# A change to a kernel

A Trainium2 kernel in raw Bass. Each change is traced through the code before it is run; then its result is given, and at the end why.

## The inputs

From the reference program:

~~~python
D_MODEL = 1024
BATCH = 1
SEQ = 256
DEPTH = 2
DEC_BATCH = 8
DEC_SEQ = 1
PAST_LEN = 1024
PAGE_SIZE = 128
PLE_DIM = 256
SSD_EXPAND = 2
SSD_D_INNER = SSD_EXPAND * D_MODEL
SSD_HEADDIM = 64
SSD_HEADS = SSD_D_INNER // SSD_HEADDIM
SSD_GROUPS = 4
SSD_HPG = SSD_HEADS // SSD_GROUPS
SSD_STATE = 128
SSD_CONV = 4
SSD_CHUNK = 128
SSD_CONV_DIM = SSD_D_INNER + 2 * SSD_GROUPS * SSD_STATE
SSD_IN_DIM = SSD_D_INNER + SSD_CONV_DIM + SSD_HEADS
NSA_HEADS = 16
NSA_KV_HEADS = 4
NSA_REP = NSA_HEADS // NSA_KV_HEADS
NSA_HEAD_DIM = D_MODEL // NSA_HEADS
NSA_BLOCK = 64
NSA_TOP_BLOCKS = 16
NSA_WINDOW = 512
NSA_QBLK = 16
NSA_KV_SLOTS = 4
NSA_IN_DIM = NSA_HEADS * NSA_HEAD_DIM + 6 * NSA_KV_HEADS * NSA_HEAD_DIM + 3 * NSA_HEADS
N_EXPERTS = 16
N_EXPERT_GROUPS = 4
EXPERTS_PER_GROUP = N_EXPERTS // N_EXPERT_GROUPS
MOE_TOP_K = 2
D_FF_EXPERT = 512
N_SSD_LAYERS = (DEPTH + 1) // 2
N_NSA_LAYERS = DEPTH // 2
DEEPNORM_ALPHA = (2.0 * DEPTH) ** 0.25
LN_EPS = 1e-5
~~~

The reference program's inputs, by name, type and shape:

~~~text
x_prompt: float32 [1, 256, 1024]
x_sample: float32 [8, 1, 1024]
state_ssm: float32 [1, 8, 32, 64, 128]
state_conv: float32 [1, 8, 3, 3072]
cache_kv: float32 [1, 80, 128, 4, 4, 64]
cache_win: float32 [1, 8, 512, 2, 4, 64]
page_table: int32 [8, 8]
p_prompt: float32 [2, 1, 256, 256]
p_sample: float32 [2, 8, 1, 256]
ssd_w_in: float32 [1, 1024, 5152]
ssd_conv_w: float32 [1, 4, 3072]
ssd_conv_b: float32 [1, 3072]
ssd_dt_bias: float32 [1, 32]
ssd_a_log: float32 [1, 32]
ssd_d: float32 [1, 32]
ssd_norm_g: float32 [1, 2048]
ssd_w_out: float32 [1, 2048, 1024]
nsa_w_in: float32 [1, 1024, 2608]
nsa_pos_w: float32 [1, 2, 64, 4]
nsa_w_out: float32 [1, 1024, 1024]
ln1_g: float32 [2, 1024]
ln1_b: float32 [2, 1024]
ln2_g: float32 [2, 1024]
ln2_b: float32 [2, 1024]
router_w: float32 [1024, 16]
router_bias: float32 [16]
moe_w_gate: float32 [2, 16, 1024, 512]
moe_w_up: float32 [2, 16, 1024, 512]
moe_w_down: float32 [2, 16, 512, 1024]
ple_proj: float32 [2, 256, 1024]
ple_gate: float32 [2, 1024, 1024]
~~~

## The kernel

This version passes the check below. Parts that the changes do not touch are left out, as marked.

~~~python
from contextlib import ExitStack
import numpy as np
import concourse.bass as bass
from concourse import mybir
F32 = mybir.dt.float32
I32 = mybir.dt.int32
ALU = mybir.AluOpType
ACT = mybir.ActivationFunctionType
AX = mybir.AxisListType
P = 128
D = 1024
KD = D // P
SEQ = 256
DB = 8
T = SEQ + DB
QT = SEQ // P
DI, HD, NH, NG, NS, NCONV = 2048, 64, 32, 4, 128, 4
CD = DI + 2 * NG * NS
JX = DI // P
JC = CD // P
AH, AKV, REP, BLK, WIN, PAST, PAGE = 16, 4, 4, 64, 512, 1024, 128
NPG = PAST // PAGE
NBP = PAST // BLK
# ... lines 24 to 26 left out
CH = 4096
# ... lines 28 to 30 left out
class Chain:
    def __init__(self, sem):
        self.sem, self.n = sem, 0
    def __call__(self, eng, ins):
        self.n += 1
        ins.then_inc(self.sem, 1)
        eng.wait_ge(self.sem, self.n)
def trunk(nc, I, O):
    root = ExitStack()
    with root:
        def sem(name):
            return root.enter_context(nc.semaphore(name))
# ... lines 43 to 46 left out
        ident = keep("ident", [P, P])
# ... lines 48 to 55 left out
        wb = keep("pos_softmax", [P, 4, BLK])
        wst = keep("pos_stat", [P, 4])
        kcd = keep("cmp_dec", [P, 4, DB, NBP])
        ptab = keep("page_table", [1, DB * NPG], I32)
        iotaT, tokid = keep("token_numbers", [P, T]), keep("token_ids", [P, 3])
        dve_step, act_step, pool_step = (Chain(sem(n)) for n in ("dve_step", "act_step", "pool_step"))
        ld_const, ld_u = sem("ld_const"), [sem(f"ld_unit{n}") for n in range(8)]
        ld_chunk = [sem("ld_chunk0"), sem("ld_chunk1")]
        chunk_count = [0, 0]
        stored = sem("stored")
        n_stored = [0]
        chunk = [ring[:, 1, c * CH:(c + 1) * CH] for c in range(3)]
        def load_chunk(sp, c, src):
            sp.dma_start(chunk[c][:, 0:src.shape[1]], src).then_inc(ld_chunk[c], 16)
        def store(eng, dst, src):
            n_stored[0] += 16
            eng.dma_start(dst, src).then_inc(stored, 16)
        proj_done, proj_taken = sem("proj_done"), sem("proj_taken")
        x_rows = [nc.dram_tensor(f"x_rows{L}", [T, D], F32, kind="Internal").ap() for L in range(2)]
        def load_unit(sp, L, n, dst):
# ... lines 76 to 82 stand in the diff
            return sp.value_load(ptab[0:1, i:i + 1], min_val=0, max_val=I["cmp_pages"].shape[0] - 1)
        def load_cmp(sp, b):
# ... lines 85 to 90 stand in the diff
        router_sems = [sem("r_" + n) for n in ("log", "sig", "turn", "gate", "rank", "slots", "xtr", "xtok", "idx", "tok", "rows", "got", "over", "row0", "row1")]
        ple_sems = [sem("e_" + n) for n in ("ld", "done", "sig", "out", "proj", "pre")]
        moe_sems = [sem("m_" + n) for n in ("gather", "packed", "gate_up", "silu", "hid", "turned", "ht", "down", "ys", "scatter", "acc")]
        over_sems = [[sem(f"over{L}_{n}") for n in ("ld", "dve", "pe", "act")] for L in range(2)]
# ... lines 95 to 98 left out
        with ExitStack() as ssd:
# ... lines 100 to 108 left out
            with ExitStack() as st:
# ... lines 110 to 118 left out
                NT = JC + 1
                taken = lambda m: 2 * (m + 1)
                nchunk = (NT + 3) // 4
                with nc.Block() as block:
                    @block.sync
                    def _(sp):
                        sp.dma_start(xT[:], I["xT"].rearrange("(k p) t -> p k t", p=P)).then_inc(ld_x, 16)
                        for c in range(nchunk):
# ... lines 127 to 129 left out
                            if c == 0:
                                for dst, name in ((convp[:], "conv_params"), (taps[:, :, 0:3, :], "conv_state"),
# ... lines 132 to 135 left out
                                    sp.dma_start(dst, I[name]).then_inc(ld_const, 16)
                                sp.dma_start(wb[:], I["pos_w"]).then_inc(ld_pos, 16)
                                sp.dma_start(ptab[:], I["page_table"]).then_inc(ld_pos, 16)
# ... lines 139 to 145 left out
                    def _(pe):
                        pe.wait_ge(ld_x, 16)
                        for m in range(NT):
# ... lines 149 to 153 left out
                            M = P if m < NT - 1 else NH
                            wc = chunk[s][:, 0:KD * (512 if m < NT - 1 else NH)].rearrange("p (k n) -> p k n", k=KD)
# ... lines 156 to 209 left out
            with ExitStack() as st:
# ... lines 211 to 246 left out
                with nc.Block() as block:
# ... lines 248 to 316 left out
                    def _(pe):
                        tr = nc.tensor.transpose
# ... lines 319 to 501 left out
            with ExitStack() as st:
# ... lines 503 to 505 left out
                o_done, o_taken, d0, t0 = proj_done, proj_taken, JC + 1, 2 * JC + 1
                base = [c * 16 for c in chunk_count]
                with nc.Block() as block:
# ... lines 509 to 524 left out
                    def _(pe):
# ... lines 526 to 531 left out
                        for m in range(KD):
# ... lines 533 to 537 left out
                            wc = chunk[c % 2].rearrange("p (k n) -> p k n", k=JX)
# ... lines 539 to 597 left out
        CAP = 64
        def tail(L, out=None):
            ld_p, e_done, e_sig, e_out, e_proj, e_pre = ple_sems
# ... lines 601 to 605 left out
            with ExitStack() as st:
# ... lines 607 to 655 left out
                with nc.Block() as block:
                    @block.sync
                    def _(sp):
                        sp.dma_start(pT, I["pT"][L].rearrange("(k p) t -> p k t", p=P)).then_inc(ld_p, 16)
                        sp.dma_start(wple, I["ple_proj"][L].rearrange("p (k n) -> p k n", k=2)).then_inc(ld_p, 16)
# ... lines 661 to 672 left out
                        def over_load(e):
                            sp.wait_ge(o_dve, NDV * e + 1)
                            for w, name in enumerate(("moe_w_gate", "moe_w_up", "moe_w_down")):
                                src = I[name][bass.ds(NE * L + e, 1)].rearrange("a p n -> (a p) n")
# ... lines 677 to 679 left out
                        sp.wait_ge(down_done, n1 + NP2)
                        overflow(sp, over_load)
                        if L == 0:
                            load_cmp(sp, 0)
# ... lines 684 to 692 stand in the diff
                                store(sp, out[:, m:m + 2, :], xT[:, m:m + 2, :])
                    @block.tensor
                    def _(pe):
                        tr, mm = nc.tensor.transpose, nc.tensor.matmul
# ... lines 697 to 776 left out
                        def turn(i):
                            pe.wait_ge(hid_ok, n1 + i + 1)
                            if i >= 1:
                                pe.wait_ge(acc_ok, n8 + 8 * (i - 1) + 5)
                            for f in range(NF):
                                last = tr(ob[0][:, f * P:(f + 1) * P], hid[:, f * P:(f + 1) * P], ident[:])
                            last.then_inc(turned, 1)
# ... lines 784 to 839 left out
                        for m in range(KD):
# ... lines 841 to 845 left out
                            wc = unit(n).rearrange("p (k n) -> p k n", k=KD)
# ... lines 847 to 852 left out
                    def _(act):
                        A_ = nc.scalar.activation
# ... lines 855 to 919 left out
                    def _(dve):
# ... lines 921 to 933 left out
                        i1 = V.tensor_tensor(e4, si, sj, ALU.is_equal)
# ... lines 935 to 960 left out
                        for q0, q1, n in ((0, 2, P), (2, 3, DB)):
                            pk = hb[0][0:n, q0 * NE:q1 * NE].rearrange("p (q e) -> p q e", e=NE)
                            i1 = V.tensor_tensor(slot[0:n, q0:q1, :], pk, insel[0:n, q0:q1, :], ALU.mult)
# ... lines 964 to 969 left out
                        def slot_gates(i, n, bank):
                            V.tensor_copy(idxi[:, i:i + n], bank[:, 0:17 * n].rearrange("p (i c) -> p i c", c=17)[:, :, 0]).then_inc(r_tok, 1)
                            V.tensor_copy(idxf[:, i:i + n], bank[:, 0:17 * n].rearrange("p (i c) -> p i c", c=17)[:, :, 0])
                            for h in range(2):
                                r, c = slice(64 * h, 64 * h + 64), 1 + 2 * i + h
                                src = bank[r, c:c + 1] if n == 1 else bank[r, 3:3 + 19 * n].rearrange("p (i c) -> p i c", c=19)[:, :, h]
                                i1 = V.tensor_copy(gcol[r, i:i + n], src)
                            dve_step(dve, i1)
                        onehot(0, 2)
                        for q0, q1, n in ((0, 2, P), (2, 3, DB)):
                            pk = hb[0][0:n, q0 * NE:q1 * NE].rearrange("p (q e) -> p q e", e=NE)
                            i1 = V.tensor_scalar(gover[0:n, q0:q1, :], pk, CAP + 0.5, None, ALU.is_gt)
# ... lines 982 to 992 left out
                        def add(i):
                            for d in range(KD):
# ... lines 995 to 997 left out
                                V.tensor_tensor(acc[:, d, :], acc[:, d, :], sc_bank[d % 4][:, 0:T], ALU.add).then_inc(acc_ok, 1)
                        for i in range(NP2):
# ... lines 1000 to 1006 left out
                            else:
                                dve.wait_ge(r_idx, 2 * L + 2)
                                slot_gates(1, NP2 - 1, ob[1])
                                for j in range(NP2):
                                    i1 = scatter_gates(j)
                                i1.then_inc(r_tok, 1)
# ... lines 1013 to 1015 left out
                        def over_add(e):
                            dve.wait_ge(o_dve, NDV * e + 1)
                            V.tensor_scalar(gox, gto[:], ident[0:NE, bass.ds(e, 1)], None, ALU.mult).then_inc(o_dve, 1)
# ... lines 1019 to 1023 left out
                            for d in range(KD):
                                dve.wait_ge(o_pe, NPE * e + NF + d + 2)
                                V.tensor_tensor(acc[:, d, :], acc[:, d, :], ob[0][:, 0:T], ALU.add).then_inc(o_dve, 1)
                        dve.wait_ge(acc_ok, n8 + 8 * NP2)
                        overflow(dve, over_add, zero_row, lambda: dve.wait_ge(o_dve, 1 + NDV * NE))
                        V.memset(cmax[:], 0.0).then_inc(r_over, 1)
                        ln_b.dve(dve)
                        for m in range(KD):
# ... lines 1032 to 1037 stand in the diff
                return nsa.enter_context(nc.sbuf_tensor(name, shape, dt))
            qT = sb("q_T", [P, KD, T])
            kvT = sb("kv_T", [P, KVT, T])
            oT = sb("o_T", [P, KD, T])
# ... lines 1042 to 1052 left out
            pc = sb("cmp_probs", [P, QT, AH, 4])
            pst = sb("cmp_stat", [P, QT, AH])
            pct = sb("cmp_probs_T", [4 * AH, SEQ])
# ... lines 1056 to 1063 left out
            ss, sw = sb("s_sel", [P, PAST + 1]), sb("s_win", [P, WIN + 1])
            sc, pcn, nb, tmp = sb("s_cmp", [P, NBP]), sb("p_cmp", [P, NBP]), sb("block_bias", [P, NBP]), sb("imp_tmp", [P, NBP])
            nmx, sums, rcp, ex_ = sb("d_negmax", [P, 3]), sb("d_sum", [P, 3]), sb("d_rcp", [P, 3]), sb("excluded", [P, 2])
            pnd = sb("p_new_diag", [P, 2, DB])
            ptd = sb("d_probs_T", [P, 12, P])
            k18 = sb("d_small_keys", [P, 2, DB, 2 + NBP])
            pcd, pnt = sb("d_pcmp_T", [NBP, P]), sb("d_pnew_T", [DB, 2, P])
            ctmp = ss[:, 0:4 * SEQ].rearrange("p (a t) -> p a t", a=4)
            qbd = chunk[2][:, 0:2 * DB * 144].rearrange("p (a c) -> p a c", a=2)
            od = chunk[2][:, 2 * DB * 144:2 * DB * 144 + 512]
# ... lines 1074 to 1088 stand in the diff
                sem("u_" + n) for n in ("score", "soft", "exp", "wgt", "scaled", "tr", "pts", "pv", "ot"))
            k18_ok, gl_ok, s_small, s_half, imp_in, imp_ok, imp_read, win_read, to_exp, exped, p_ok, t_ok, t_taken, o_head, o_turned = (
                sem("d_" + n) for n in ("k18", "gl", "s_small", "s_half", "imp_in", "imp", "imp_read", "win_read", "to_exp", "exped", "p", "t", "tk",
                                        "o_head", "o_turned"))
# ... lines 1093 to 1096 left out
            def load_kv(sp, j):
                s = KV_SLOT[j]
                for g in range(4):
                    if j < 4:
                        b, table, first = 2 * g + j % 2, "ksel_pages", 4 * (j // 2)
                    elif j < 6:
                        sp.dma_start(kv_buf[s][:, g * 1024:(g + 1) * 1024].rearrange("p (c t) -> p c t", c=2), I["kwin"][2 * g + j - 4]).then_inc(ld_kv[s], 16)
                        continue
                    elif (j - 6) % 3 == 2:
                        sp.dma_start(kv_buf[s][:, g * 1024:(g + 1) * 1024].rearrange("p (a c) -> p a c", a=4), I["vwin"][2 * g + (j - 6) // 3]).then_inc(ld_kv[s], 16)
                        continue
                    else:
                        b, table, first = 2 * g + (j - 6) // 3, "vsel_pages", 4 * ((j - 6) % 3)
                    pages = [page_number(sp, b * NPG + first + q) for q in range(4)]
                    for q in range(4):
                        src = I[table][bass.ds(pages[q], 1)].rearrange("a p c -> (a p) c")
                        sp.dma_start(kv_buf[s][:, (4 * g + q) * 256:(4 * g + q + 1) * 256], src).then_inc(ld_kv[s], 16)
# ... lines 1114 to 1119 stand in the diff
                    for b in range(3, DB):
                        sp.wait_ge(c_used, b - 2)
                        load_cmp(sp, b)
                    for j in range(3):
                        sp.wait_ge(c_used, 6 + j)
                        load_kv(sp, j)
                    sp.wait_ge(tile_done, d0 + 20)
                    load_kv(sp, 3)
                    sp.wait_ge(tile_done, d0 + 21)
# ... lines 1129 to 1149 stand in the diff
                        nc.gpsimd.tensor_scalar(s[:, 0:P], s[:, 0:P], wgt[:, u % 6, 0:1], None, ALU.mult).then_inc(scaled, 1)
                        nc.gpsimd.tensor_scalar(s[:, P:3 * P], s[:, P:3 * P], wgt[:, u % 6, 1:2], None, ALU.mult).then_inc(scaled, 1)
                @block.tensor
                def _(pe):
                    tr, mm = nc.tensor.transpose, nc.tensor.matmul
                    for m in range(NT):
                        c, s = m // 4, (m // 4) % 2
                        if m % 4 == 0:
                            pe.wait_ge(ld_chunk[s], n_base[s] + 16 * (c // 2 + 1))
                        if m >= 8:
                            pe.wait_ge(tile_taken, t0 + m - 7)
                        M = P if m < NT - 1 else 3 * AH
                        wc = chunk[s][:, 0:KD * (512 if m < NT - 1 else M)].rearrange("p (k n) -> p k n", k=KD)
# ... lines 1163 to 1165 left out
                    def score(pair):
                        i, kt = pair // 2, (K_WIN if pair % 2 else K_SEL) + pair // 8
                        if pair:
                            pe.wait_ge(soft_done, 4 * pair)
# ... lines 1170 to 1175 left out
                    def turn(u):
                        pe.wait_ge(scaled, 2 * u + 2)
                        if u >= 2:
                            pe.wait_ge(pts_ok, u - 1)
                        elif u == 0:
                            pe.wait_ge(vtok_ok, 2)
                        for a in range(3):
                            last = tr(pt[2 + u % 2][:, a * P:(a + 1) * P], sbuf[:, u % 6, a * P:(a + 1) * P], ident[:])
                        last.then_inc(tr_ok, 1)
                    def values(pair):
                        i, v = pair // 2, pair % 2
                        ob = pt[4 + i % 2]
                        if v == 0:
                            if i == 0:
                                pe.wait_ge(pct_ok, 3)
                            if i >= 2:
                                pe.wait_ge(ot_ok, i - 1)
                            mm(ob[:, 0:SEQ], vci[:, i, :], pct[:], start=True, stop=False, skip_group_check=True)
                        pe.wait_ge(pts_ok, 2 * pair + 2)
# ... lines 1195 to 1198 left out
                            vw = slice(v * 256 + (2 * (i // 4) + half) * 64, v * 256 + (2 * (i // 4) + half) * 64 + 64)
                            mm(ob[64 * half:64 * half + 64, P:SEQ], vtok[:, 1, vw], pts[:, half, SEQ:3 * P], start=False, stop=v == 1,
                               skip_group_check=True).then_inc(pv_ok, 1)
                    def dec_keys(j):
# ... lines 1203 to 1209 stand in the diff
                            for g in range(4):
                                q0 = (2 * g + t) * P + 32 * g
                                last = mm(dp[a][32 * g:32 * g + 32, :], qbd[:, p, q0:q0 + 32], k5[:, g, :, p, :], start=t == 0 and p == 0, stop=t == 1 and p == 1)
                        last.then_inc(kv_used, 1)
                    def dec_small():
                        pe.wait_ge(s_half, 1)
                        pe.wait_ge(k18_ok, 1)
                        for t in range(2):
                            for p in range(2):
                                for g in range(4):
                                    q0 = (2 * g + t) * P + 32 * g
                                    mm(dp[0][32 * g:32 * g + 32, 0:2 + NBP], qbd[:, p, q0:q0 + 32], k18[:, p, 2 * g + t, :], start=t == 0 and p == 0, stop=t == 1 and p == 1)
                        pe.wait_ge(gl_ok, 1)
                        mm(dp[0][:, 18:21], gl[:].rearrange("k b h -> k (b h)"), gsel[:], start=True, stop=True).then_inc(s_small, 1)
                    def dec_importance():
                        pe.wait_ge(imp_in, 1)
                        mm(dp[0][:, 32:32 + NBP], g4[:], pcn[:], start=True, stop=True).then_inc(imp_ok, 1)
                    def dec_window(j):
                        t, s = j - 4, KV_SLOT[j]
                        if j == 4:
                            pe.wait_ge(s_half, 2)
                        pe.wait_ge(ld_kv[s], kv_landed(j))
                        k4 = kv_buf[s].rearrange("p (g c t) -> p g c t", g=4, c=2)
                        for p in range(2):
                            for g in range(4):
                                q0 = (2 * g + t) * P + 32 * g
                                last = mm(dp[1][32 * g:32 * g + 32, :], qbd[:, p, q0:q0 + 32], k4[:, g, p, :], start=t == 0 and p == 0, stop=t == 1 and p == 1)
                        last.then_inc(kv_used, 1)
                    def turn_cmp_values(n):
                        if n == 0:
                            pe.wait_ge(imp_read, 1)
                        elif n == 1:
                            pe.wait_ge(win_read, 1)
                        else:
                            pe.wait_ge(t_taken, n - 1)
                        for b in range(2):
                            for p in range(2):
                                last = tr(dp[n % 2][0:NBP, (2 * b + p) * P:(2 * b + p + 1) * P], kcd[:, 2 + p, 2 * n + b, :], ident[:])
# ... lines 1248 to 1255 stand in the diff
                    def turn_small():
                        pe.wait_ge(t_taken, 6)
                        tr(dp[1][0:NBP, 0:P], sc[:], ident[:])
                        tr(dp[1][0:DB, P:2 * P], pnd[:, 0, :], ident[:])
                        tr(dp[1][0:DB, 2 * P:3 * P], pnd[:, 1, :], ident[:]).then_inc(t_ok, 1)
                    def dec_values(j):
                        t, r, s = (j - 6) // 3, (j - 6) % 3, KV_SLOT[j]
                        o = [dp[0][32 * g:32 * g + 32, t * 256:(t + 1) * 256] for g in range(4)]
                        if j == 6:
                            pe.wait_ge(t_taken, 8)
# ... lines 1266 to 1276 left out
                        last.then_inc(kv_used, 1)
# ... lines 1278 to 1305 left out
                    for i in range(KD):
                        if i == 4:
                            pe.wait_ge(vnew_ok, 1)
                        last = tr((pt[5], dp[1])[i // 4][0:64, (i % 4) * P:(i % 4 + 1) * P], vx[:, i * 64:(i + 1) * 64], ident[:])
                    last.then_inc(pre_tr, 1)
                    for pair in range(NU // 2):
                        if pair + 2 < NU // 2:
# ... lines 1313 to 1340 stand in the diff
                        if pair >= 1:
                            values(pair - 1)
                        if 12 <= pair <= 14:
                            dec_values(2 * pair - 17)
                        turn(2 * pair + 1)
# ... lines 1346 to 1348 left out
                def _(act):
                    A_ = nc.scalar.activation
                    for m in range(NT):
                        act.wait_ge(tile_done, d0 + m + 1)
                        if m < KD:
                            A_(qT[:, m, :], pb[m % 8][:, 0:T], ACT.Copy, scale=QS).then_inc(tile_taken, 1)
                        elif m < NT - 1:
                            A_(kvT[:, m - KD, :], pb[m % 8][:, 0:T], ACT.Copy).then_inc(tile_taken, 1)
                        else:
                            A_(gT_[:], pb[m % 8][0:3 * AH, 0:T], ACT.Sigmoid).then_inc(tile_taken, 1)
                        c = (m + 1) // 4 + 1
                        if (m + 1) % 4 == 0 and 2 <= c < nchunk:
                            load_chunk(act, c % 2, I["nsa_w_in"][c] if c < nchunk - 1 else I["nsa_w_gates"])
                    def exps(u):
                        act.wait_ge(soft_done, 2 * u + 2)
                        if u >= 6:
                            act.wait_ge(wgt_ok, u - 5)
# ... lines 1366 to 1381 stand in the diff
                        act.wait_ge(pre_tr, q + 1)
                        A_(vtok[:, q, :], pt[2 + q][:], ACT.Copy).then_inc(vtok_ok, 1)
                    act.wait_ge(cexp_in, 1)
                    A_(pc[:], pc[:], ACT.Exp).then_inc(cexp, 1)
                    exps(2)
                    exps(3)
# ... lines 1388 to 1408 stand in the diff
                @block.vector
# ... lines 1410 to 1427 stand in the diff
                    for p in range(2):
                        for half in range(2):
                            r = slice(64 * half, 64 * half + 64)
                            i1 = V.tensor_copy(qbd[r, p, :].rearrange("q (b c) -> q b c", c=144)[:, :, 8 * p + 4 * half:8 * p + 4 * half + 4],
                                               qT[r, 4 * p:4 * p + 4, SEQ:T].rearrange("q r b -> q b r"))
                    i1.then_inc(q_ok, 1)
                    dve.wait_ge(tile_taken, t0 + KD + 4)
                    for a in range(4):
                        i1 = V.tensor_tensor(ctmp[:, a, :].rearrange("p (n l) -> p n l", l=BLK), kvT[:, a, 0:SEQ].rearrange("p (n l) -> p n l", l=BLK),
                                             wb[:, a:a + 1, :].to_broadcast([P, 4, BLK]), ALU.mult)
                    dve_step(dve, i1)
                    V.tensor_reduce(kc[:].rearrange("p a n -> p (a n)"), ctmp[:].rearrange("p a (n l) -> p (a n) l", l=BLK), AX.X, ALU.add).then_inc(kc_ok, 1)
                    dve.wait_ge(kc_ok, 1)
                    for p in range(2):
                        for half in range(2):
                            r, base = slice(64 * half, 64 * half + 64), 288 * p + 16 * half
                            V.tensor_copy(kcx[r, p, half, :], kc[r, p, :])
                            i1 = V.tensor_copy(vx[r, base:base + 272].rearrange("q (r c) -> q r c", c=68)[:, :, 0:4],
                                               kc[r, 2 + p:3 + p, :].to_broadcast([64, 4, 4]))
                    i1.then_inc(kc_ok, 1)
                    compress(DB - 1)
                    dve.wait_ge(ld_nc, 16 * 11)
                    def soft(u):
# ... lines 1451 to 1456 left out
                        V.tensor_reduce(nm[:, u % 6, 0:1], s[:, 0:P], AX.X, ALU.max, negate=True).then_inc(soft_done, 1)
                        V.tensor_reduce(nm[:, u % 6, 1:2], s[:, P:3 * P], AX.X, ALU.max, negate=True).then_inc(soft_done, 1)
# ... lines 1459 to 1468 left out
                    def take_half(a):
                        dve.wait_ge(kv_used, 2 * a + 2)
                        V.tensor_tensor(ss[:, a * 512:(a + 1) * 512], dp[a][:], biasd[:, a * 512:(a + 1) * 512], ALU.add).then_inc(s_half, 1)
                    def cmp_scores():
# ... lines 1473 to 1477 left out
                        V.tensor_reduce(nmx[:, 0:1], sc[:], AX.X, ALU.max, negate=True).then_inc(to_exp, 1)
                    def cmp_probs():
                        dve.wait_ge(exped, 1)
                        dve_step(dve, V.reciprocal(rcp[:, 0:1], sums[:, 0:1]))
                        V.tensor_scalar(pcn[:], sc[:], rcp[:, 0:1], None, ALU.mult).then_inc(imp_in, 1)
                        dve.wait_ge(imp_in, 1)
                        V.tensor_scalar(sc[:], pcn[:], gd[:, 0:1], None, ALU.mult).then_inc(p_ok, 1)
                    def exclude():
                        dve.wait_ge(imp_ok, 1)
                        V.tensor_copy(tmp[:], dp[0][:, 32:32 + NBP]).then_inc(imp_read, 1)
                        dve.wait_ge(imp_read, 1)
                        dve_step(dve, V.tensor_reduce(ex_[:, 0:1], tmp[:, 1:NBP], AX.X, ALU.min))
                        dve_step(dve, V.tensor_scalar(nb[:], tmp[:], ex_[:, 0:1], None, ALU.is_equal))
                        dve_step(dve, V.tensor_tensor(nb[:], nb[:], idx[:], ALU.mult))
                        dve_step(dve, V.tensor_reduce(ex_[:, 1:2], nb[:, 1:NBP], AX.X, ALU.max))
                        dve_step(dve, V.tensor_scalar(nb[:], idx[:], ex_[:, 1:2], NEG, ALU.is_equal, ALU.mult))
                        s3 = ss[:, 0:PAST].rearrange("p (n l) -> p n l", l=BLK)
                        dve_step(dve, V.tensor_tensor(s3, s3, nb[:].unsqueeze(2).to_broadcast([P, NBP, BLK]), ALU.add))
                        V.tensor_reduce(nmx[:, 1:2], ss[:], AX.X, ALU.max, negate=True).then_inc(to_exp, 1)
                    def window_scores():
                        dve.wait_ge(kv_used, 6)
# ... lines 1499 to 1507 stand in the diff
                        V.tensor_scalar(pnd[:, v - 1, :], mb[:], x[:, x.shape[1] - 1:x.shape[1]], None, ALU.mult).then_inc(p_ok, 1)
                    soft(0)
                    soft(1)
                    dve.wait_ge(pre_tr, 3)
                    V.tensor_copy(gtok[:], dp[0][:, 0:96].rearrange("p (q c) -> p q c", q=QT)).then_inc(gtok_ok, 1)
                    dve.wait_ge(pre_tr, 4)
                    V.tensor_copy(vnew[:], dp[1][0:DB, :]).then_inc(vnew_ok, 1)
# ... lines 1515 to 1522 left out
                    V.tensor_tensor(f(pc), f(pc), bc, ALU.subtract).then_inc(cexp_in, 1)
# ... lines 1524 to 1530 left out
                    dve.wait_ge(gtok_ok, 1)
                    dve_step(dve, V.tensor_tensor(pst[:], pst[:], g3[:, :, :, 0], ALU.mult))
                    V.tensor_tensor(f(pc), f(pc), bc, ALU.mult).then_inc(pc_ok, 1)
# ... lines 1534 to 1536 left out
                    V.tensor_copy(vci[:, 0:4, :], pt[5][0:64, :].rearrange("p (i m) -> p i m", i=4)).then_inc(pct_ok, 1)
                    V.tensor_copy(vci[:, 4:8, :], dp[1][0:64, :].rearrange("p (i m) -> p i m", i=4)).then_inc(pct_ok, 1)
                    for u in range(NU):
                        if u + 4 < NU:
# ... lines 1541 to 1547 stand in the diff
                            for p in range(2):
                                V.tensor_copy(k18[:, p, :, 0:1], kvT[:, K_SEL + p, SEQ:T].unsqueeze(2))
                                V.tensor_copy(k18[:, p, :, 1:2], kvT[:, K_WIN + p, SEQ:T].unsqueeze(2))
                                i1 = V.tensor_copy(k18[:, p, :, 2:2 + NBP], kcd[:, p, :, :])
# ... lines 1552 to 1569 stand in the diff
                            V.tensor_copy(pnt[:], dp[1][0:DB, P:3 * P].rearrange("p (a c) -> p a c", a=2)).then_inc(t_taken, 1)
                        if u >= 7 and (u - 7) % 4 == 0:
                            out_tile((u - 7) // 4)
                    out_tile(KD - 1)
                    dve.wait_ge(o_turned, 1)
                    for p in range(2):
                        for half in range(2):
                            for t in range(2):
                                r, h0 = slice(64 * half, 64 * half + 64), 8 * p + 4 * half
                                V.tensor_copy(oT[r, 4 * p:4 * p + 4, SEQ:T].rearrange("q r (g t) -> q t g r", t=2)[:, t],
                                              dp[1][r, (2 * t + p) * P:(2 * t + p + 1) * P].rearrange("q (g x h) -> q x g h", x=2, h=AH)[:, t, :, h0:h0 + 4])
            chunk_count[0] += (nchunk + 1) // 2
# ... lines 1582 to 1597 stand in the diff
                @block.vector
                def _(dve):
                    for m in range(KD):
                        dve.wait_ge(o_done, d0 + m + 1)
# ... lines 1602 to 1610 stand in the diff
            def _(sp):
                sp.wait_ge(stored, n_stored[0])
def consts():
    c = {}
    r = np.arange(P)
    c["ident"] = np.eye(P, dtype=np.float32)
# ... lines 1617 to 1644 left out
def kernel(x_prompt, x_sample, state_ssm, state_conv, cache_kv, cache_win, page_table, p_prompt, p_sample,
# ... lines 1646 to 1694 left out
    I = {n: nc.dram_tensor("in_" + n, a.shape, mybir.dt.from_np(a.dtype), kind="ExternalInput").ap() for n, a in ins.items()}
# ... lines 1696 to 1709 left out
~~~

## The check

Each version is built for the chip and then run in the instruction-level simulator with its race detector on. The run must end, and the outputs must be finite and agree with the reference within bounds. A version can fail by a data race, a semaphore race, a deadlock, NaN or inf, wrong values, a read of memory that it has not written, or a refusal by the build. The simulator fills memory that was never written with NaN and refuses most reads of bytes that still belong to an earlier tile.

## Change 1, to the kernel above

~~~diff
--- before.py
+++ after.py
@@ -76,7 +76,7 @@
             i, r = n // 6, n % 6
             src = I[("moe_w_gate", "moe_w_up", "moe_w_down")[r // 2]][NE * L + 2 * i + r % 2] if i < NE // 2 else I["ple_gate"][2 * L + r]
             sp.dma_start(dst, src).then_inc(ld_u[n % 8], 16)
-        ld_cmp = [sem(f"ld_cmp{n}") for n in range(3)]
+        ld_cmp, c_used = [sem(f"ld_cmp{n}") for n in range(3)], sem("c_used")
         cmp_slot = lambda b: (b + 2) % 3
         cmp_buffer = lambda b: ring[:, 0, cmp_slot(b) * CH:(cmp_slot(b) + 1) * CH].rearrange("p (n c t) -> p n c t", n=NPG, c=4)
         def page_number(sp, i):
@@ -85,6 +85,12 @@
             pages = [page_number(sp, b * NPG + n) for n in range(NPG)]
             for n in range(NPG):
                 sp.dma_start(cmp_buffer(b)[:, n], I["cmp_pages"][bass.ds(pages[n], 1)].rearrange("a p c t -> (a p) c t")).then_inc(ld_cmp[cmp_slot(b)], 16)
+        def cmp_multiply(eng, b, a):
+            x = cmp_buffer(b)[:, :, a, :].rearrange("p n (c l) -> p n c l", l=BLK)
+            return eng.tensor_tensor(x, x, wb[:, a:a + 1, :].unsqueeze(1).to_broadcast([P, NPG, 2, BLK]), ALU.mult)
+        def cmp_sum(eng, b, a):
+            x = cmp_buffer(b)[:, :, a, :].rearrange("p n (c l) -> p n c l", l=BLK)
+            return eng.tensor_reduce(kcd[:, a, b, :].rearrange("p (n c) -> p n c", c=2), x, AX.X, ALU.add)
         def unit_value(L, n):
             return 16 * (L * (7 if n % 8 < 2 else 6) + n // 8 + 1)
         ln_sems = [sem("ln_" + n) for n in ("mean", "cent", "sq", "var", "sqrt", "norm", "out")]
@@ -684,9 +690,8 @@
                             sp.wait_ge(ln_sems[0], 2 * L + 2)
                             for c in range(2):
                                 load_chunk(sp, c, I["nsa_w_in"][c])
-                            for c in range(2):
-                                sp.wait_ge(e_done, 4 * c + 4)
-                                load_cmp(sp, 1 + c)
+                            sp.wait_ge(e_done, 4)
+                            load_cmp(sp, 1)
                         if out is not None:
                             for m in range(0, KD, 2):
                                 sp.wait_ge(e_out, KD * L + m + 2)
@@ -1032,6 +1037,16 @@
                             dve.wait_ge(e_sig, KD * L + m + 1)
                             dve_step(dve, V.tensor_tensor(sgm[:, m % 2, :], sgm[:, m % 2, :], ple[:, m, :], ALU.mult))
                             V.tensor_tensor(xT[:, m, :], sgm[:, m % 2, :], acc[:, m, :], ALU.add).then_inc(e_out, 1)
+                            if L == 0 and m < 4:
+                                if m == 0:
+                                    dve.wait_ge(ld_cmp[cmp_slot(0)], 16 * NPG)
+                                i1 = cmp_multiply(V, 0, m)
+                                if m == 3:
+                                    dve_step(dve, i1)
+                            elif L == 0:
+                                i1 = cmp_sum(V, 0, m - 4)
+                                if m == 7:
+                                    i1.then_inc(c_used, 1)
         tail(0)
         with ExitStack() as nsa:
             def sb(name, shape, dt=F32):
@@ -1074,15 +1089,16 @@
             pb = [nsa.enter_context(nc.psum_tensor(f"na{i}", [P, 512], F32)) for i in range(8)]
             pt, dp = pb[0:6], pb[6:8]
             kv_buf = [ring[:, 0, n * CH:(n + 1) * CH] for n in range(3)] + chunk[0:2]
-            KV_SLOT = (1, 2, 0, 3, 4, 1, 2, 0, 3, 1, 2, 0)
+            KV_SLOT = (1, 2, 0, 3, 4, 1, 2, 0, 3, 4, 1, 2)
             kv_dmas = lambda j: 4 if j in (4, 5, 8, 11) else 16
             kv_landed = lambda j: sum(16 * kv_dmas(m) for m in range(j + 1) if KV_SLOT[m] == KV_SLOT[j])
             tile_done, tile_taken, d0, t0 = proj_done, proj_taken, JC + 1 + KD, 2 * JC + 1 + KD
             NT = KD + KVT + 1
             nchunk = (NT + 3) // 4
             n_base = [16 * c for c in chunk_count]
-            c_used = sem("c_used")
+            c_mult = sem("c_mult")
             ld_kv, kv_used, q_zero, q_ok, ld_nc = [sem(f"d_ldkv{n}") for n in range(5)], sem("d_kv_used"), sem("d_q_zero"), sem("d_q_ok"), sem("n_ld")
+            ld_wo = sem("n_ld_wo")
             kc_ok, pre_tr, vtok_ok, gtok_ok, vnew_ok, csc, cexp_in, cexp, pc_ok, pc_tr, pct_ok = (
                 sem("h_" + n) for n in ("kc", "pre_tr", "vtok", "gtok", "vnew", "csc", "cexp_in", "cexp", "pc", "pc_tr", "pct"))
             score_done, soft_done, ex_done, wgt_ok, scaled, tr_ok, pts_ok, pv_ok, ot_ok = (
@@ -1114,6 +1130,7 @@
             with nc.Block() as block:
                 @block.sync
                 def _(sp):
+                    load_cmp(sp, 2)
                     for dst, n in ((dm, "dist_masked"), (cbias, "cmp_bias"), (cmask, "cmp_mask"), (biasd, "bias_dec"), (biasw, "bias_win"), (cbd, "bias_cmp"),
                                    (g4, "same_group"), (idx, "block_idx"), (mb, "batch_mask"), (gmask, "gate_mask"), (gsel, "gate_sel")):
                         sp.dma_start(dst[:], I[n]).then_inc(ld_nc, 16)
@@ -1129,21 +1146,23 @@
                     load_kv(sp, 4)
                     sp.wait_ge(tile_taken, t0 + NT)
                     store(sp, O["kv"], kvT[:])
-                    for j in range(5, 9):
+                    for j in range(5, 12):
                         sp.wait_ge(kv_used, j - 4)
                         load_kv(sp, j)
-                    for j in range(9, 12):
-                        sp.wait_ge(kv_used, j - 3)
-                        load_kv(sp, j)
-                    load_chunk(sp, 1, I["nsa_w_out"][1])
+                    sp.wait_ge(kv_used, 8)
+                    sp.dma_start(kv_buf[0], I["nsa_w_out"][0]).then_inc(ld_wo, 16)
                     sp.wait_ge(kv_used, 9)
-                    load_chunk(sp, 0, I["nsa_w_out"][0])
-                    for n in (1, 2, 0):
-                        sp.wait_ge(kv_used, 12 if n == 0 else 9 + n)
+                    sp.dma_start(kv_buf[3], I["nsa_w_out"][1]).then_inc(ld_wo, 16)
+                    for n in (1, 2):
+                        sp.wait_ge(kv_used, 10 + n)
                         load_unit(sp, 1, n, kv_buf[n])
                 @block.gpsimd
                 def _(pool):
                     nc.gpsimd.memset(qbd, 0.0).then_inc(q_zero, 1)
+                    for b in range(1, DB):
+                        pool.wait_ge(ld_cmp[cmp_slot(b)], 16 * NPG * (b // 3 + 1))
+                        for a in range(2, 4):
+                            cmp_multiply(nc.gpsimd, b, a).then_inc(c_mult, 1)
                     for u in range(NU):
                         pool.wait_ge(wgt_ok, u + 1)
                         s = sbuf[:, u % 6, :]
@@ -1203,7 +1222,9 @@
                         t, a, s = j % 2, j // 2, KV_SLOT[j]
                         if j == 0:
                             pe.wait_ge(q_ok, 1)
-                            pe.wait_ge(pct_ok, 2)
+                            pe.wait_ge(gtok_ok, 1)
+                        if j == 1:
+                            pe.wait_ge(pct_ok, 3)
                         pe.wait_ge(ld_kv[s], kv_landed(j))
                         k5 = kv_buf[s].rearrange("p (g q c t) -> p g q c t", g=4, q=4, c=2)
                         for p in range(2):
@@ -1248,8 +1269,8 @@
                         last.then_inc(t_ok, 1)
                     def turn_probs(n):
                         pe.wait_ge(t_taken, n + 3)
-                        pe.wait_ge(p_ok, 2 if n < 2 else 3)
-                        x = ss[:, n * 512:(n + 1) * 512] if n < 2 else sw[:, 0:WIN]
+                        pe.wait_ge(p_ok, 2 if n == 0 else 3)
+                        x = ss[:, (n - 1) * 512:n * 512] if n else sw[:, 0:WIN]
                         for a in range(4):
                             last = tr(dp[n % 2][:, a * P:(a + 1) * P], x[:, a * P:(a + 1) * P], ident[:])
                         last.then_inc(t_ok, 1)
@@ -1313,28 +1334,30 @@
                             score(pair + 2)
                         if pair == 0:
                             pe.wait_ge(pc_ok, 1)
-                            pe.wait_ge(gtok_ok, 1)
+                            pe.wait_ge(pct_ok, 2)
                             for q in range(QT):
-                                last = tr(dp[0][0:64, q * P:(q + 1) * P], pc[:, q].rearrange("p h n -> p (h n)"), ident[:])
+                                last = tr(dp[1][0:64, q * P:(q + 1) * P], pc[:, q].rearrange("p h n -> p (h n)"), ident[:])
                             last.then_inc(pc_tr, 1)
-                        if 1 <= pair <= 4:
-                            dec_keys(pair - 1)
-                        if 5 <= pair <= 6:
-                            dec_window(pair - 1)
-                        if pair == 7:
+                        if pair <= 3:
+                            dec_keys(pair)
+                        if pair == 5:
+                            dec_window(4)
+                        if pair == 6:
                             dec_importance()
-                        if 9 <= pair <= 10:
-                            turn_cmp_values(2 * pair - 18)
+                        if 8 <= pair <= 9:
+                            turn_cmp_values(2 * pair - 16)
+                        if 10 <= pair <= 11:
+                            turn_probs(2 * pair - 20)
+                        turn(2 * pair)
+                        if pair == 3:
+                            dec_small()
+                        if pair == 5:
+                            dec_window(5)
+                        if 8 <= pair <= 9:
+                            turn_cmp_values(2 * pair - 15)
+                        if pair == 10:
+                            turn_probs(1)
                         if pair == 11:
-                            turn_probs(0)
-                            turn_probs(1)
-                        turn(2 * pair)
-                        if pair == 4:
-                            dec_small()
-                        if 9 <= pair <= 10:
-                            turn_cmp_values(2 * pair - 17)
-                        if pair == 11:
-                            turn_probs(2)
                             turn_small()
                         if 12 <= pair <= 14:
                             dec_values(2 * pair - 18)
@@ -1366,16 +1389,15 @@
                         s = sbuf[:, u % 6, :]
                         A_(s[:, 0:P], s[:, 0:P], ACT.Exp, bias=nm[:, u % 6, 0:1], accum_out=sm[:, u % 6, 0:1]).then_inc(ex_done, 1)
                         A_(s[:, P:3 * P], s[:, P:3 * P], ACT.Exp, bias=nm[:, u % 6, 1:2], accum_out=sm[:, u % 6, 1:2]).then_inc(ex_done, 1)
-                    def dec_exp(n):
-                        act.wait_ge(to_exp, n + 1)
-                        x = (sc, ss, sw)[n]
+                    def dec_exp(x, n, ready):
+                        act.wait_ge(to_exp, ready)
                         A_(x[:], x[:], ACT.Exp, bias=nmx[:, n:n + 1], accum_out=sums[:, n:n + 1]).then_inc(exped, 1)
                     def take_cmp_values(n):
                         act.wait_ge(t_ok, n + 1)
                         A_(vcd[:, 2 * n:2 * n + 2, :].rearrange("p b d -> p (b d)"), dp[n % 2][0:NBP, :], ACT.Copy).then_inc(t_taken, 1)
                     def take_probs(n):
                         act.wait_ge(t_ok, n + 5)
-                        A_(ptd[:, 4 * n:4 * n + 4, :].rearrange("p a c -> p (a c)"), dp[n % 2][:], ACT.Copy).then_inc(t_taken, 1)
+                        A_(ptd[:, 4 * (n + 2) % 12:4 * (n + 2) % 12 + 4, :].rearrange("p a c -> p (a c)"), dp[n % 2][:], ACT.Copy).then_inc(t_taken, 1)
                     exps(0)
                     exps(1)
                     for q in range(QT):
@@ -1388,21 +1410,20 @@
                     for u in range(NU):
                         if u + 4 < NU:
                             exps(u + 4)
-                        if u == 11:
-                            dec_exp(0)
-                        if u in (17, 18):
-                            dec_exp(u - 16)
-                        if u == 22:
-                            take_probs(0)
-                            take_probs(1)
+                        if u == 9:
+                            dec_exp(sc, 0, 1)
+                        if u == 13:
+                            dec_exp(sw, 2, 2)
+                        if u == 15:
+                            dec_exp(ss, 1, 3)
                         act.wait_ge(tr_ok, u + 1)
                         if u >= 2:
                             act.wait_ge(pv_ok, u - 1)
                         A_(pts[:, u % 2, :], pt[2 + u % 2][:, 0:3 * P], ACT.Copy).then_inc(pts_ok, 1)
-                        if 18 <= u <= 21:
-                            take_cmp_values(u - 18)
-                        if u == 22:
-                            take_probs(2)
+                        if 16 <= u <= 19:
+                            take_cmp_values(u - 16)
+                        if 20 <= u <= 22:
+                            take_probs(u - 20)
                         if u == 30:
                             act.wait_ge(kv_used, 12)
                             A_(od, dp[0][:], ACT.Copy).then_inc(o_head, 1)
@@ -1410,18 +1431,18 @@
                 def _(dve):
                     V = nc.vector
                     def compress(b):
-                        x4 = [cmp_buffer(b)[:, :, a, :].rearrange("p n (c l) -> p n c l", l=BLK) for a in range(4)]
                         dve.wait_ge(ld_cmp[cmp_slot(b)], 16 * NPG * (b // 3 + 1))
-                        for a in range(4):
-                            i1 = V.tensor_tensor(x4[a], x4[a], wb[:, a:a + 1, :].unsqueeze(1).to_broadcast([P, NPG, 2, BLK]), ALU.mult)
-                        dve_step(dve, i1)
-                        for a in range(4):
-                            i1 = V.tensor_reduce(kcd[:, a, b, :].rearrange("p (n c) -> p n c", c=2), x4[a], AX.X, ALU.add)
-                        i1.then_inc(c_used, 1)
+                        cmp_multiply(V, b, 0)
+                        dve_step(dve, cmp_multiply(V, b, 1))
+                        cmp_sum(V, b, 0)
+                        cmp_sum(V, b, 1)
+                        dve.wait_ge(c_mult, 2 * b)
+                        cmp_sum(V, b, 2)
+                        cmp_sum(V, b, 3).then_inc(c_used, 1)
                     V.memset(kcx[:], 0.0)
                     i1 = V.memset(vx[:], 0.0)
                     dve_step(dve, i1)
-                    for b in range(DB - 1):
+                    for b in range(1, DB - 1):
                         compress(b)
                     dve.wait_ge(q_zero, 1)
                     dve.wait_ge(tile_taken, t0 + KD)
@@ -1499,9 +1520,8 @@
                         V.tensor_tensor(sw[:, 0:WIN], dp[1][:], biasw[:], ALU.add).then_inc(win_read, 1)
                         dve.wait_ge(win_read, 1)
                         V.tensor_reduce(nmx[:, 2:3], sw[:], AX.X, ALU.max, negate=True).then_inc(to_exp, 1)
-                    def dec_probs(v):
-                        x = (None, ss, sw)[v]
-                        dve.wait_ge(exped, 1 + v)
+                    def dec_probs(x, v, ready):
+                        dve.wait_ge(exped, ready)
                         dve_step(dve, V.reciprocal(rcp[:, v:v + 1], sums[:, v:v + 1]))
                         dve_step(dve, V.tensor_tensor(rcp[:, v:v + 1], rcp[:, v:v + 1], gd[:, v:v + 1], ALU.mult))
                         dve_step(dve, V.tensor_scalar(x[:], x[:], rcp[:, v:v + 1], None, ALU.mult))
@@ -1541,7 +1561,7 @@
                             soft(u + 4)
                         if u == 0:
                             dve.wait_ge(pc_tr, 1)
-                            V.tensor_copy(pct[:], dp[0][0:64, 0:SEQ]).then_inc(pct_ok, 1)
+                            V.tensor_copy(pct[:], dp[1][0:64, 0:SEQ]).then_inc(pct_ok, 1)
                         if u + 2 < NU:
                             scale(u + 2)
                         if u == 1:
@@ -1552,18 +1572,20 @@
                             i1.then_inc(k18_ok, 1)
                         if u == 2:
                             V.tensor_tensor(gl[:], gT_[:, SEQ:T].unsqueeze(2).to_broadcast([48, DB, AH]), gmask[:].unsqueeze(1).to_broadcast([48, DB, AH]), ALU.mult).then_inc(gl_ok, 1)
-                        if u in (6, 10):
-                            take_half((u - 6) // 4)
-                        if u == 10:
+                        if u in (4, 8):
+                            take_half(u // 4 - 1)
+                        if u == 8:
                             cmp_scores()
-                        if u == 13:
+                        if u == 11:
                             cmp_probs()
-                        if u == 15:
+                        if u == 12:
                             window_scores()
+                        if u == 14:
+                            exclude()
                         if u == 16:
-                            exclude()
-                        if u in (20, 21):
-                            dec_probs(u - 19)
+                            dec_probs(sw, 2, 2)
+                        if u == 18:
+                            dec_probs(ss, 1, 3)
                         if u == 24:
                             dve.wait_ge(t_ok, 8)
                             V.tensor_copy(pcd[:], dp[1][0:NBP, 0:P])
@@ -1582,16 +1604,15 @@
             chunk_count[1] += nchunk // 2
             o_done, o_taken = proj_done, proj_taken
             d0, t0 = (n + JC + 2 * KD + KVT + 2 for n in (0, JC))
-            base = [16 * c for c in chunk_count]
             with nc.Block() as block:
                 @block.tensor
                 def _(pe):
                     for m in range(KD):
                         if m % 4 == 0:
-                            pe.wait_ge(ld_chunk[m // 4], base[m // 4] + 16)
+                            pe.wait_ge(ld_wo, 16 * (m // 4 + 1))
                         if m >= 4:
                             pe.wait_ge(o_taken, t0 + m - 3)
-                        wc = chunk[m // 4].rearrange("p (k n) -> p k n", k=KD)
+                        wc = kv_buf[3 * (m // 4)].rearrange("p (k n) -> p k n", k=KD)
                         for k in range(KD):
                             last = nc.tensor.matmul(pb[m % 4][:, 0:T], wc[:, k, (m % 4) * P:(m % 4 + 1) * P], oT[:, k, :], start=k == 0, stop=k == KD - 1)
                         last.then_inc(o_done, 1)
@@ -1602,9 +1623,9 @@
                         nc.vector.scalar_tensor_tensor(xT[:, m, :], xT[:, m, :], ALPHA, pb[m % 4][:, 0:T], ALU.mult, ALU.add).then_inc(o_taken, 1)
                 @block.sync
                 def _(sp):
+                    sp.wait_ge(o_done, d0 + 4)
+                    load_unit(sp, 1, 0, kv_buf[0])
                     sp.wait_ge(stored, n_stored[0])
-            for c in range(2):
-                chunk_count[c] += 1
         tail(1, out=O["y"])
         with nc.Block() as block:
             @block.sync
~~~

### Trace

1. Hunks in order.
   - `c_used` moves to the root. `cmp_multiply` and `cmp_sum` are new and work on `cmp_buffer(b)`, `wb` and `kcd`.
   - tail(0) sync: only `load_cmp(sp, 1)` remains after `e_done` 4.
   - tail(0) DVE: batch 0 is compressed inside the m loop.
   - `KV_SLOT` is altered, `c_mult` and `ld_wo` are new, and `load_cmp(sp, 2)` opens the NSA block.
   - The sync tail has new kv thresholds, and `nsa_w_out` goes to `kv_buf[0]` and `kv_buf[3]` on `ld_wo`.
   - Pool multiplies a=2,3 for b=1..7.
   - PE: `dec_keys` waits, `turn_probs` order, the `pc` transposes move to `dp[1]`, and the pair schedule shifts.
   - ACT: `dec_exp` and `take_probs`. DVE: `compress`, `dec_probs` and u numbers.
   - Output projection reads `kv_buf[0]` and `kv_buf[3]`, unit 0 is loaded there, and the `chunk_count` bump goes.

2. Batch 0 in tail(0). DVE waits `ld_cmp[2]` at 16*8=128, multiplies a=0..3 at m=0..3, and `dve_step` at m=3 waits for the last, the DVE queue being strict FIFO. The sums come at m=4..7, and m=7 gives `c_used`=1. `kcd` is a root tensor. The `ld_pos` wait covering `wb` and `ptab` is left out; the earlier page loads already needed `ptab`.

3. Batches 1 to 7. Slots (b+2)%3: b=1→0, 2→1, 3→2, 4→0, 7→0. Loading b=3 waits `c_used` 1 (batch 0, slot 2). b=4 waits 2 (batch 1, slot 0). Can Pool still be using a slot when it is reloaded? `dve.wait_ge(c_mult, 2 * b)` precedes the `c_used` increment, and Pool makes two increments per b from b=1, so b=1 needs 2 and b=7 needs 14. Pool's halves a=2,3 are disjoint from DVE's a=0,1. Operands are SBUF fp32, one partition dim plus three, legal on Pool. Pool's `ld_cmp` values 128, 256, 384 match b//3+1. No slot is overwritten early.

4. Slot 1 for batch 2 is loaded at the start of the NSA block, after tail(0)'s block has ended. kv loads j=0,1,2 go to slots 1, 2, 0 at `c_used` 6, 7, 8, whose last batches are 5, 6, 7.

5. `KV_SLOT` = (1,2,0,3,4,1,2,0,3,4,1,2). Load j waits `kv_used` j-4 for j=5..11. j=5 reuses slot 1 of j=0 (needs 1). j=8 reuses slot 3 of j=3 (needs 4). j=9 reuses slot 4 of j=4 (needs 5). j=10 reuses slot 1 of j=5 (needs 6). j=11 reuses slot 2 of j=6 (needs 7). Each matches, and no two tiles of one slot are in flight together. After that, slot 0 ends at j=7 (8), slot 3 at j=8 (9), slot 1 at 11 and slot 2 at 12, as the sync waits say.

6. PSUM `dp` banks at pair 0. The `pc` transposes write `dp[1]` after `pct_ok` 2, which follows the DVE read of `dp[1]` into `vci`. `dec_keys(0)` writes `dp[0]` after `gtok_ok`. Is the open group of `dec_keys(0)` and `(1)` disturbed in `dp[0]`? Nothing else writes that bank between. `dec_keys(1)` waits `pct_ok` 3, so DVE has read `pct` before `dec_keys(2)` writes `dp[1]`.

7. Middle trips.
   - PE pair p begins with score(p+2), needing `soft_done` 4(p+2), so DVE has finished iteration 2p-2.
   - `dec_small` at pair 3 waits `s_half` 1 from DVE u=4, which needs score(4) from PE pair 2 and `exps(6)` from ACT u=2. No cycle.
   - `dec_window(4)` at pair 5 waits `s_half` 2 from u=8.
   - `dec_importance` at pair 6 waits `imp_in` from u=11, whose `exped` 1 comes from ACT u=9.
   - `window_scores` (u=12) needs `kv_used` 6 from pair 5. `exclude` (u=14) needs `imp_ok` from pair 6.

8. Softmax order. `to_exp` runs 1=sc, 2=sw, 3=ss; ACT uses those at u=9, 13, 15, and `exped` has the same order. `dec_probs(sw, 2, 2)` at u=16 and `(ss, 1, 3)` at u=18 use the right `sums` and `pnd` columns. `p_ok` 2 now means sw, as `turn_probs(0)` expects.

9. Transposes.
   - Pair 8 does cmp values 0 and 1 behind `imp_read` and `win_read`; pair 9 does 2 and 3 behind `t_taken` 1 and 2. ACT takes them at u=16..19, and u=16 needs `pv_ok` 15, given by values(7) in pair 8.
   - Pair 10: probs 0 and 1 at `t_taken` 3 and 4. Pair 11: probs 2 at 5, small at 6.
   - `4 * (n + 2) % 12` gives 8, 0, 4: window to 8..11, selected halves to 0 and 4. Values agree with the old layout.
   - `t_taken` reaches 8 with DVE u=24, before which PE needs only score(14).

10. `ld_wo`. Sync issues `sp.dma_start(kv_buf[0], I["nsa_w_out"][0]).then_inc(ld_wo, 16)` after `kv_used` 8 and `sp.dma_start(kv_buf[3], I["nsa_w_out"][1]).then_inc(ld_wo, 16)` after `kv_used` 9. Does anything between them wait for the first to land? `kv_used` is raised by PE's `dec_values(8)`, which reads slot 3 and waits only for its own `ld_kv`. So both transfers can be in flight.

11. The reader is `pe.wait_ge(ld_wo, 16 * (m // 4 + 1))`: at m=0 it wants 16. The Trainium skill's DMA page says each of up to 16 engines posts its own +1, and that two DMAs in flight sharing one semaphore let a wait for the first be met by the second's early completions. Being on the SP queue does not order them. 10 from the first and 6 from the second pass the wait, with `kv_buf[0]` partly stale from kv tile j=7. Could the block end close it? Sync there waits `kv_used` 11 and 12 and issues unit loads; none waits `ld_wo`. The removed code used `ld_chunk[0]` and `ld_chunk[1]` separately, so each wait had one source. The wait at 32 for m=4 is exact.

12. Remaining end. `o_done` at d0+4: earlier counts sum to JC+1+KD+(KD+KVT+1), equal to d0, so unit 0 overwrites `kv_buf[0]` only after m=0..3 have read it. No later `ld_chunk` increment depends on the dropped bump among the printed lines.

13. Weighing. The slot rotation, the Pool split and the `dp` bank schedule all close on named waits, and no deadlock shows. The open item is the wait for 16 on `ld_wo`, which increments from two unordered DMAs can meet. It would be reported as a semaphore race ahead of any data effect. The doubt is whether the detector treats the two same-queue transfers as ordered, or the first has always landed in time.

Verdict before the run: it fails with a semaphore race (chance of passing: 30 in 100).

### Result

The version failed with a semaphore race.

~~~text
SemaphoreRace: PE (I-9589) waits for semaphore $178 n_ld_wo >= 16, which can be met by SP (I-7780) (incremented it to 16) and also by SP (I-7782) (incremented it to 32): on hardware the wait may pass after either.
~~~

## Trying a fix

Step 11 found this: I-7780 and I-7782 are the two SP transfers of `nsa_w_out` on `n_ld_wo` ($178), and the PE wait for 16 (I-9589) can be met by either. Each transfer needs its own semaphore, which keeps both in flight.

~~~diff
--- before.py
+++ after.py
@@ -1099,5 +1099,5 @@
             c_mult = sem("c_mult")
             ld_kv, kv_used, q_zero, q_ok, ld_nc = [sem(f"d_ldkv{n}") for n in range(5)], sem("d_kv_used"), sem("d_q_zero"), sem("d_q_ok"), sem("n_ld")
-            ld_wo = sem("n_ld_wo")
+            ld_wo = [sem("n_ld_wo0"), sem("n_ld_wo1")]
             kc_ok, pre_tr, vtok_ok, gtok_ok, vnew_ok, csc, cexp_in, cexp, pc_ok, pc_tr, pct_ok = (
                 sem("h_" + n) for n in ("kc", "pre_tr", "vtok", "gtok", "vnew", "csc", "cexp_in", "cexp", "pc", "pc_tr", "pct"))
@@ -1151,7 +1151,7 @@
                         load_kv(sp, j)
                     sp.wait_ge(kv_used, 8)
-                    sp.dma_start(kv_buf[0], I["nsa_w_out"][0]).then_inc(ld_wo, 16)
+                    sp.dma_start(kv_buf[0], I["nsa_w_out"][0]).then_inc(ld_wo[0], 16)
                     sp.wait_ge(kv_used, 9)
-                    sp.dma_start(kv_buf[3], I["nsa_w_out"][1]).then_inc(ld_wo, 16)
+                    sp.dma_start(kv_buf[3], I["nsa_w_out"][1]).then_inc(ld_wo[1], 16)
                     for n in (1, 2):
                         sp.wait_ge(kv_used, 10 + n)
@@ -1610,5 +1610,5 @@
                     for m in range(KD):
                         if m % 4 == 0:
-                            pe.wait_ge(ld_wo, 16 * (m // 4 + 1))
+                            pe.wait_ge(ld_wo[m // 4], 16)
                         if m >= 4:
                             pe.wait_ge(o_taken, t0 + m - 3)
~~~

With one transfer per semaphore, the count 16 has a single source at m=0 and at m=4, so neither wait can pass on the other's increments. The patch takes one more of the 256 semaphores on the core, of which some are reserved; `n_ld_wo` was $178 with a few dozen still to follow, so the total should fit. The slot waits and the `dp` bank schedule close on the printed lines. A second fault hidden behind this one, likely in left-out lines, is the remaining risk. Chance of passing: 85 in 100.

The patched version passed the check.

The run confirms that the race on the shared semaphore is gone and that it hid no second fault that this check finds; the patched version was not run on a chip. The patch cures the fault: each wait for 16 now counts a single transfer. It adds no order, both loads can still be in flight, and the rest of the change stays. It gives up one more semaphore. The printed lines show no other place to mend.

## Why change 1 failed

A wait for part of a shared count is sound if the increments it does not count are ordered after it, or after the increments it counts. Step 11's rule from the Trainium skill's DMA page shows why a common queue gives neither. Before the change each weight half had its own semaphore.

A chip could meet the fault: PE could multiply by stale bytes in `kv_buf[0]`, giving wrong values at some timings.

The trace in hindsight. Steps 10 and 11 decided it, and both hold. The message settles step 13's doubt: the checker does not order the two SP transfers.

Step 6 is false in "DVE has read `pct`": `V.tensor_copy(pct[:], dp[1][0:64, 0:SEQ])` reads `dp[1]` and writes `pct`. The order it drew, `pct_ok` 3 before `dec_keys(2)` writes `dp[1]`, still holds.

Step 2 leaned on left-out lines for the `ld_pos` wait, step 10 leaned on them for what `dec_values(8)` waits for, which the message bears out, and step 12 spoke only for printed lines about the dropped bump. The patched version passes with the slot rotation, Pool split and bank schedule unchanged, so the check found no fault there.

To carry over. When loads move from per-buffer semaphores to one shared semaphore, check each wait below the final total: unless the increments it does not count are ordered after it, or after the increments it counts, that wait has more than one possible source.
